# FFN up-projection weight sums: one of the per-chunk DMA accumulations kept on each of two slots, the other two sums moved to the vector engine, with new slot order, release points and semaphore counts

A Trainium2 kernel in raw Bass, reviewed for correctness before it was run.

## The reference

~~~python
import jax, jax.numpy as jnp
from jax import lax
import numpy as np
D_MODEL = 2048
BATCH = 1
SEQ = 512
DEPTH = 1
CHUNK = 64
N_BRANCH = 4
BRANCH_W = D_MODEL // 4
GMLP_BLOCK = 128
GMLP_GROUPS = 4
GMLP_GW = BRANCH_W // GMLP_GROUPS
HEAD_DIM = 64
N_Q_HEADS = BRANCH_W // HEAD_DIM
N_KV_HEADS = 2
Q_PER_KV = N_Q_HEADS // N_KV_HEADS
WINDOW = 128
WIN_CHUNKS = WINDOW // CHUNK
POOL_WINDOWS = (2, 4, 8, 16)
POOL_GROUPS = 4
POOL_GW = BRANCH_W // POOL_GROUPS
POOL_OUT_GW = D_MODEL // POOL_GROUPS
CONV_W = 31
D_FF = -(-8 * D_MODEL // (3 * 256)) * 256
IN_A = 2 * BRANCH_W
IN_B_Q = N_Q_HEADS * HEAD_DIM
IN_B_KV = N_KV_HEADS * HEAD_DIM
IN_B = IN_B_Q + 2 * IN_B_KV
IN_C = BRANCH_W
IN_D = 2 * BRANCH_W
D_IN = IN_A + IN_B + IN_C + IN_D
NEG = float(np.finfo(np.float32).min)
kernel_name = "hybrid_gated_parallel_mixers_chunk_causal"
def rms_norm(x, g, eps=1e-6):
    xf = x.astype(jnp.float32)
    y = xf * lax.rsqrt(jnp.mean(xf * xf, axis=-1, keepdims=True) + eps)
    return (y * g.astype(jnp.float32)).astype(x.dtype)
def layer_norm(x, g, b, eps=1e-5):
    xf = x.astype(jnp.float32)
    mu = jnp.mean(xf, axis=-1, keepdims=True)
    var = jnp.mean(jnp.square(xf - mu), axis=-1, keepdims=True)
    y = (xf - mu) * lax.rsqrt(var + eps)
    return (y * g.astype(jnp.float32) + b.astype(jnp.float32)).astype(x.dtype)
def shift_chunks(t, s):
    if s == 0:
        return t
    return jnp.concatenate([jnp.zeros_like(t[:, :s]), t[:, :-s]], axis=1)
def gmlp_mixer(za, v_g, v_b, w_s, b_s):
    B, S, _ = za.shape
    z = jax.nn.gelu(za, approximate=False)
    u, v = z[..., :BRANCH_W], z[..., BRANCH_W:]
    v = layer_norm(v, v_g, v_b)
    vb = v.reshape(B, S // GMLP_BLOCK, GMLP_BLOCK, GMLP_GROUPS, GMLP_GW)
    pos_chunk = jnp.arange(GMLP_BLOCK) // CHUNK
    mask = pos_chunk[:, None] >= pos_chunk[None, :]
    ws = jnp.where(mask[None], w_s, 0.0)
    sv = jnp.einsum('gij,bnjgc->bnigc', ws, vb) + b_s.T[None, None, :, :, None]
    return u * sv.reshape(B, S, BRANCH_W)
def sliding_window_attention(q, k, v, sinks):
    B, S, _ = q.shape
    nC = S // CHUNK
    q = q.reshape(B, nC, CHUNK, N_KV_HEADS, Q_PER_KV, HEAD_DIM)
    k = k.reshape(B, nC, CHUNK, N_KV_HEADS, HEAD_DIM)
    v = v.reshape(B, nC, CHUNK, N_KV_HEADS, HEAD_DIM)
    shifts = range(WIN_CHUNKS - 1, -1, -1)
    kb = jnp.concatenate([shift_chunks(k, s) for s in shifts], axis=2)
    vb = jnp.concatenate([shift_chunks(v, s) for s in shifts], axis=2)
    scores = jnp.einsum('bnqkgd,bnjkd->bnkgqj', q, kb).astype(jnp.float32) * (HEAD_DIM ** -0.5)
    slot_shift = (WIN_CHUNKS - 1) - jnp.arange(WINDOW) // CHUNK
    valid = jnp.arange(nC)[:, None] >= slot_shift[None, :]
    scores = jnp.where(valid[None, :, None, None, None, :], scores, NEG)
    sink = jnp.broadcast_to(sinks.astype(jnp.float32).reshape(1, 1, N_KV_HEADS, Q_PER_KV, 1, 1),
                            scores.shape[:-1] + (1,))
    p = jax.nn.softmax(jnp.concatenate([scores, sink], axis=-1), axis=-1)[..., :WINDOW]
    o = jnp.einsum('bnkgqj,bnjkd->bnqkgd', p.astype(v.dtype), vb)
    return o.reshape(B, S, BRANCH_W)
def multiscale_pool(xc, w_map, scale):
    B, S, _ = xc.shape
    xg = xc.reshape(B, S, POOL_GROUPS, POOL_GW).astype(jnp.float32)
    cs = jnp.pad(jnp.cumsum(xg, axis=1), ((0, 0), (1, 0), (0, 0), (0, 0)))
    t = jnp.arange(S)
    outs = []
    for g, w in enumerate(POOL_WINDOWS):
        upper = cs[:, 1:, g]
        lower = jnp.pad(cs[:, :S + 1 - w, g], ((0, 0), (w - 1, 0), (0, 0)))
        cnt = jnp.minimum(t + 1, w).astype(jnp.float32)[None, :, None]
        outs.append((upper - lower) / cnt - xg[:, :, g])
    pooled = jnp.stack(outs, axis=2).astype(xc.dtype)
    y = jnp.einsum('bsgc,gcd->bsgd', pooled, w_map).reshape(B, S, D_MODEL)
    return y * scale
def conformer_conv(zd, w_dw, b_dw, ln_g, ln_b, w_pw):
    a, gate = zd[..., :BRANCH_W], zd[..., BRANCH_W:]
    y = a * jax.nn.sigmoid(gate)
    y = lax.conv_general_dilated(y, w_dw[:, None, :], window_strides=(1,),
                                 padding=[(CONV_W - 1, 0)],
                                 dimension_numbers=('NWC', 'WIO', 'NWC'),
                                 feature_group_count=BRANCH_W) + b_dw
    y = jax.nn.silu(layer_norm(y, ln_g, ln_b))
    return y @ w_pw
def setup_inputs(seed: int = 0) -> dict:
    key = jax.random.key(seed)
    ks = jax.random.split(key, 32)
    L, D = DEPTH, D_MODEL
    def nrm(k, shape, scale):
        return jax.random.normal(k, shape, jnp.float32) * scale
    def gain(k, shape):
        return 1.0 + nrm(k, shape, 0.05)
    return {
        "x": nrm(ks[0], (BATCH, SEQ, D), 1.0),
        "norm_mix_pre": gain(ks[1], (L, D)),
        "norm_mix_post": gain(ks[2], (L, D)),
        "norm_ffn_pre": gain(ks[3], (L, D)),
        "norm_ffn_post": gain(ks[4], (L, D)),
        "w_in": nrm(ks[5], (L, D, D_IN), D ** -0.5),
        "a_vnorm_g": gain(ks[6], (L, BRANCH_W)),
        "a_vnorm_b": nrm(ks[7], (L, BRANCH_W), 0.02),
        "a_w_s": nrm(ks[8], (L, GMLP_GROUPS, GMLP_BLOCK, GMLP_BLOCK), GMLP_BLOCK ** -0.5),
        "a_b_s": gain(ks[9], (L, GMLP_GROUPS, GMLP_BLOCK)),
        "a_w_out": nrm(ks[10], (L, BRANCH_W, D), BRANCH_W ** -0.5),
        "b_sinks": nrm(ks[11], (L, N_Q_HEADS), 0.5),
        "b_w_out": nrm(ks[12], (L, BRANCH_W, D), BRANCH_W ** -0.5),
        "c_w_map": nrm(ks[13], (L, POOL_GROUPS, POOL_GW, POOL_OUT_GW), POOL_GW ** -0.5),
        "c_scale": gain(ks[14], (L, D)),
        "d_w_dw": nrm(ks[15], (L, CONV_W, BRANCH_W), CONV_W ** -0.5),
        "d_b_dw": nrm(ks[16], (L, BRANCH_W), 0.02),
        "d_ln_g": gain(ks[17], (L, BRANCH_W)),
        "d_ln_b": nrm(ks[18], (L, BRANCH_W), 0.02),
        "d_w_out": nrm(ks[19], (L, BRANCH_W, D), BRANCH_W ** -0.5),
        "w_gate": nrm(ks[20], (L, N_BRANCH, D, D), D ** -0.5),
        "b_gate": nrm(ks[21], (L, N_BRANCH, D), 0.02),
        "w_o": nrm(ks[22], (L, D, D), D ** -0.5),
        "w_ffn_in": nrm(ks[23], (L, D, 2 * D_FF), D ** -0.5),
        "w_ffn_out": nrm(ks[24], (L, D_FF, D), D_FF ** -0.5),
    }
def reference(x, norm_mix_pre, norm_mix_post, norm_ffn_pre, norm_ffn_post, w_in,
              a_vnorm_g, a_vnorm_b, a_w_s, a_b_s, a_w_out, b_sinks, b_w_out,
              c_w_map, c_scale, d_w_dw, d_b_dw, d_ln_g, d_ln_b, d_w_out,
              w_gate, b_gate, w_o, w_ffn_in, w_ffn_out):
    o_b = IN_A
    o_c = o_b + IN_B
    o_d = o_c + IN_C
    for l in range(DEPTH):
        h = rms_norm(x, norm_mix_pre[l])
        z = h @ w_in[l]
        za, zb, zc, zd = z[..., :o_b], z[..., o_b:o_c], z[..., o_c:o_d], z[..., o_d:]
        q = zb[..., :IN_B_Q]
        k = zb[..., IN_B_Q:IN_B_Q + IN_B_KV]
        v = zb[..., IN_B_Q + IN_B_KV:]
        y_a = gmlp_mixer(za, a_vnorm_g[l], a_vnorm_b[l], a_w_s[l], a_b_s[l]) @ a_w_out[l]
        y_b = sliding_window_attention(q, k, v, b_sinks[l]) @ b_w_out[l]
        y_c = multiscale_pool(zc, c_w_map[l], c_scale[l])
        y_d = conformer_conv(zd, d_w_dw[l], d_b_dw[l], d_ln_g[l], d_ln_b[l], d_w_out[l])
        merged = jax.nn.sigmoid(h @ w_gate[l, 0] + b_gate[l, 0]) * y_a
        merged = merged + jax.nn.sigmoid(h @ w_gate[l, 1] + b_gate[l, 1]) * y_b
        merged = merged + jax.nn.sigmoid(h @ w_gate[l, 2] + b_gate[l, 2]) * y_c
        merged = merged + jax.nn.sigmoid(h @ w_gate[l, 3] + b_gate[l, 3]) * y_d
        x = x + rms_norm(merged @ w_o[l], norm_mix_post[l])
        h2 = rms_norm(x, norm_ffn_pre[l])
        gu = h2 @ w_ffn_in[l]
        f = (jax.nn.silu(gu[..., :D_FF]) * gu[..., D_FF:]) @ w_ffn_out[l]
        x = x + rms_norm(f, norm_ffn_post[l])
    return x
_drawn_inputs = setup_inputs
def setup_inputs(seed=0):
    import zlib
    import numpy as np
    out = dict(_drawn_inputs(seed))
    spreads = {}
    factors = {'a_vnorm_g': 3.343,
     'a_vnorm_b': 8.0,
     'a_b_s': 3.03,
     'b_sinks': 8.0,
     'd_b_dw': 3.766,
     'd_ln_g': 2.732,
     'd_ln_b': 8.0,
     'b_gate': 8.0}
    for name, (base, spread) in spreads.items():
        noise = np.random.default_rng([zlib.crc32(name.encode()), seed]).standard_normal(out[name].shape)
        drawn = base * np.exp(spread * noise) if base else spread * noise
        out[name] = __import__('jax').numpy.asarray(drawn.astype(out[name].dtype))
    for name, factor in factors.items():
        out[name] = (out[name] * factor).astype(out[name].dtype)
    return out
~~~

## The kernel before

This version passed the check below.

Parts that the change does not touch are left out, as marked.

~~~python
from contextlib import ExitStack
import numpy as np
import concourse.bass as bass
from concourse import mybir
F32 = mybir.dt.float32
F16 = mybir.dt.float16
I32 = mybir.dt.int32
ALU = mybir.AluOpType
ACT = mybir.ActivationFunctionType
AX = mybir.AxisListType
P = 128
D = 2048
S = 512
HS = S // 2
KT = D // P
KP = KT // 2
BW = 512
BT = BW // P
NB = S // P
DFF = 5632
FT = DFF // P
FP = FT // 2
HD = 64
CONV_W = 31
POOL_WINDOWS = (2, 4, 8, 16)
CHUNK = 64
RMS_EPS, LN_EPS = 1e-6, 1e-5
MASKED = -1e30
DVE_ADDS = ((6, 10, 2, 0), (7, 12, 4, 0))
POOL_ADDS = ((0, 0, 4, 1), (1, 4, 4, 1), (3, 12, 4, 1), (5, 4, 4, 0))
PE_ADDS = ((2, 8, 2, 1), (2, 10, 2, 1), (4, 0, 2, 0), (4, 2, 2, 0), (6, 8, 2, 0))
PE_BANKS = (2, 3, 4, 5, 0)
SUM_BANK, RINV_BANK = (1, 0), (7, 6)
FFN_TURNS = 10
FFN_BANK = (0, 2, 4, 0)
GATE_BANK = (0, 0, 2, 0)
WSCALE = 256.0
UNSCALE = 1.0 / WSCALE
UW = KP * P
STAGES, RING = 8, 4
SU = 7
N_IN = 13
PAIRS = KT // 2
C_D, C_B, C_AV, C_AU, C_C = 0, 4, 7, 9, 11
BRANCHES = (3, 1, 0, 2)
PLAIN_O, PLAIN_FFN = 2, 4
PIECES = (8, 7, 7)
PIECE_AT = (0, 8, 15)
NX = len(PIECES) * PAIRS
U_G0 = 4 * N_IN
U_G = U_G0 + 4 * 5
GU = 4 * (SU + 1)
U_O = U_G + (PAIRS - 1) * GU
O_UNIT = [U_O + 4 * c if c < PLAIN_O else U_O + 4 * PLAIN_O + SU * (c - PLAIN_O) + max(0, c - PAIRS + 5) for c in range(PAIRS)]
E_UNIT = [O_UNIT[c] - 1 for c in range(PAIRS - 4, PAIRS)]
U_F = O_UNIT[PAIRS - 1] + SU
U_FS = U_F + 4 * (PLAIN_FFN - 1)
U_X = U_FS + SU * (FT - PLAIN_FFN)
U_END = U_X + SU * NX
Q_X = 4 * N_IN + 20 * PAIRS + 4 * PAIRS + 4 * FT
CS_G, CS_O = 0, 4 * (PAIRS - 1)
CS_F = CS_O + PAIRS - PLAIN_O
CS_X = CS_F + FT - PLAIN_FFN
E_G, E_O = N_IN, N_IN + 4
E_F = E_O + PAIRS
UNIT_AT, UNIT_W, UNIT_SUMS, FREED = [], [], [], []
def plain_units(widths):
    for w in widths:
        FREED.append(len(UNIT_AT) + 1)
        UNIT_AT.append(len(FREED) - 1)
        UNIT_W.append(w)
        UNIT_SUMS.append(0)
def strassen_units(cs, width=UW, order=range(7)):
    u, q = len(UNIT_AT), len(FREED)
    UNIT_AT.extend([(q, q + 2, q + 2, q, q + 1, q + 3, q + 3)[i] for i in order])
    UNIT_SUMS.extend([(0, 0, 4 * cs + 2, 4 * cs + 3, 4 * cs + 1, 0, 4 * cs + 4)[i] for i in order])
    UNIT_W.extend((width,) * SU)
    FREED.extend((u + 4, u + 5, u + 7, u + 7))
def added_units(width=UW):
    u, q = len(UNIT_AT), len(FREED)
    UNIT_AT.extend((q + 1, q + 3, q, q + 3, q + 1, q + 2, q + 3))
    UNIT_SUMS.extend((0,) * SU)
    UNIT_W.extend((width,) * SU)
    FREED.extend((u + 3, u + 5, u + 6, u + 7))
for _ in range(N_IN):
    plain_units((UW,) * 4)
for b in BRANCHES:
    plain_units((UW,) * 4 + ((2 * P,) if b == 2 else (UW,)))
for jj in range(1, PAIRS):
    for j, b in enumerate(BRANCHES):
        strassen_units(CS_G + 4 * (jj - 1) + j)
        plain_units((2 * P,) if b == 2 else (UW,))
for _ in range(PLAIN_O):
    plain_units((UW,) * 4)
for c in range(PLAIN_O, PAIRS):
    if c >= PAIRS - 4:
        plain_units((UW,))
    assert len(UNIT_AT) == O_UNIT[c]
    strassen_units(CS_O + c - PLAIN_O)
assert len(UNIT_AT) == U_F
for _ in range(PLAIN_FFN - 1):
    plain_units((UW,) * 4)
for c in range(FT - PLAIN_FFN):
    added_units()
assert len(UNIT_AT) == U_X and len(FREED) == Q_X
for n in range(NX - 1):
    strassen_units(CS_F + n, PIECES[n % 3] * P)
strassen_units(CS_F + NX - 1, PIECES[-1] * P, (0, 1, 2, 4, 5, 3, 6))
assert len(UNIT_AT) == U_END
X_SLOTS = (4, 5, 6, 7, 0)
SLOT, PREV, LANDS = [], [], []
for q in range(len(FREED)):
    slot = q % STAGES if q < Q_X else X_SLOTS[(q - Q_X) % 5]
    had = [r for r in range(max(0, q - 2 * STAGES), q) if SLOT[r] == slot]
    SLOT.append(slot)
    PREV.append(had[-1] if had else None)
    LANDS.append(16 + (LANDS[had[-1]] if had else 0))
DONE = [None] * U_END
FIRST_FFN = [(E_UNIT + [U_F + i for i in range(4)])[n] for n in (0, 4, 1, 5, 2, 3, 6, 7)]
for n, u in enumerate([u for u in range(U_F) if u not in E_UNIT] + FIRST_FFN + list(range(U_F + 4, U_END))):
    DONE[u] = n + 1
RING_UNITS = [u for u in range(U_END) if u not in E_UNIT]
WSLOT, WPREV = {u: n % RING for n, u in enumerate(RING_UNITS)}, dict(zip(RING_UNITS[RING:], RING_UNITS))
V_PRE, V_POST, V_FPRE, V_FPOST, V_CS = 0, KT, 2 * KT, 3 * KT, 4 * KT
V_BG = 5 * KT
V_DW = V_BG + 4 * KT
V_DB = V_DW + CONV_W * BT
V_LG = V_DB + BT
V_LB = V_LG + BT
NV = V_LB + BT
R_VG, R_VB, R_BS, R_SK = 0, BW, 2 * BW, 3 * BW
NR = 3 * BW + 8
HALF0, HALF1 = slice(0, 64), slice(64, 128)
SQ_SLOT = (0, 1, 2, 3, 1, 2, 3, 1)
SCORES_AT, NORMALIZE_AT, PROBS_AT, HEADS_AT = (15, 17, 20, 23), (15, 18, 21, 24), (16, 19, 22, 25), (17, 20, 23, 26)
# ... lines 136 to 145 left out
def block_program(nc, x, w_in, w_gate, w_branch, w_c, w_o, w_ffn_in, w_ffn_out, vecs_d, rows_d, ws_d,
                  out, x2_spill, t_spill, y_spill):
    with ExitStack() as ctx:
        def sb(name, shape, dt):
            return ctx.enter_context(nc.sbuf_tensor(name, shape, dt))
        def sem(name):
            return ctx.enter_context(nc.semaphore(name))
        K2 = KT * S
        b2 = BT * S
        stage = sb("stage", [P, STAGES, UW], F32)
        wq = sb("wq", [P, RING, 2, UW], F16)
        region_t = sb("region_t", [P, K2], F32)
        region_f = sb("region_f", [P, K2 + K2 + K2 // 2 + K2], F32)
# ... lines 159 to 180 left out
        H, O, E, X = 0, K2, 2 * K2, 2 * K2 + K2 // 2
        SET = "p (h r i l s) -> p h r i l s"
# ... lines 183 to 197 left out
        E_UP = E + NR + BT * P + 2 * P
# ... lines 199 to 214 left out
        FREE = FP * 3 * HS
# ... lines 216 to 242 left out
        psum = ctx.enter_context(nc.psum_tensor("psum", [P, 8, S], F32))
# ... lines 244 to 247 left out
        Y_BANK = 6
# ... lines 249 to 305 left out
        def _(sp):
            def load(q, src, width=UW):
                if PREV[q] is not None:
                    sp.wait_ge(lo_ready, FREED[PREV[q]])
                sp.dma_start(stage[:, SLOT[q], 0:width], src).then_inc(landed[SLOT[q]], 16)
            sp.dma_start(vecs[:, :], vecs_d).then_inc(vecs_landed, 16)
            for i in range(PAIRS):
# ... lines 313 to 367 left out
            sp.wait_ge(t_spilled, 16 * PIECE_AT[2])
            sp.wait_ge(unit_done, U_FS)
            bring_sums(1, 3)
            load_x(1, 0)
# ... lines 372 to 397 left out
            def bring_x2(r, u):
# ... lines 399 to 401 left out
                sp.dma_start(x2b[:, r // 2, some, :], x2_spill[:, r // 2, some, :]).then_inc(x2_landed[r], 16)
            for n in range(3, NX):
                u = U_X + SU * (n - 1)
                for j in range(4):
                    load_x(n, j)
                    if n % 3 == 1 and j == 2:
                        c = n // 3 - 1
                        sp.wait_ge(y_kept, 2 * c + 2)
                        sp.dma_start(y_spill[:, 2 * c:2 * c + 2, :], cb).then_inc(y_spilled, 16)
                        if n == NX - 2:
                            bring_x2(3, u + 1)
                    if n == NX - 1 and j == 0:
                        bring_x2(1, u - SU + 2)
                        bring_x2(2, u - SU + 3)
                        bring_x2(0, u - SU + 4)
            sp.wait_ge(unit_done, DONE[U_END - 2 * SU - 1])
            sp.wait_ge(y_spilled, 16 * (PAIRS - 1))
            sp.dma_start(ffn[:, 0:12, :], y_spill[:, 0:12, :]).then_inc(y_landed[0], 16)
            sp.wait_ge(unit_done, DONE[U_END - SU - 1])
            sp.dma_start(ffn[:, 12:14, :], y_spill[:, 12:14, :]).then_inc(y_landed[1], 16)
            def store(first, n, half):
# ... lines 423 to 441 left out
        def _(pool):
# ... lines 443 to 445 left out
            nc.gpsimd.memset(mask, 0.0).then_inc(pool_step, 1)
            pool.wait_ge(pool_step, step.up())
            nc.gpsimd.memset(mask[HALF0, 0:CHUNK], MASKED).then_inc(consts_ready, 1)
            nc.gpsimd.memset(mask[HALF0, 3 * CHUNK:4 * CHUNK], MASKED).then_inc(consts_ready, 1)
            pool.wait_ge(consts_ready, 3)
            nc.gpsimd.memset(mask[HALF1, 0:2 * CHUNK], MASKED).then_inc(consts_ready, 1)
            pool.wait_ge(consts_ready, 4)
            pool.wait_ge(ident_zero, 1)
            nc.gpsimd.affine_select(out=ident[:, :], in_=ident[:, :], compare_op=ALU.not_equal, fill=1.0,
                                    base=0, pattern=[[-1, P]], channel_multiplier=1).then_inc(ident_ready, 1)
            nc.gpsimd.iota(posi[:, :], [[1, 16]], base=1, channel_multiplier=0).then_inc(posi_ready, 1)
            pool.wait_ge(ws_landed, 16)
            pool.wait_ge(ident_ready, 1)
            pool.wait_ge(posi_ready, 1)
            nc.gpsimd.memset(wst[HALF1, :, 0:CHUNK], 0.0).then_inc(wst_masked, 1)
            pool.wait_ge(wst_masked, 1)
            for i in range(BT):
                pool.wait_ge(gate_open, i + 1)
                nc.gpsimd.tensor_tensor(glu[:, i, :], squares[:, 2 * (i % 2), :], squares[:, 2 * (i % 2) + 1, :],
                                        ALU.mult).then_inc(glu_ready, 1)
            pool.wait_ge(evicted1, C_C + 2)
            for g in range(BT):
                if g >= 2:
                    pool.wait_ge(win_used, g - 1)
                src = c_x[:, g, :]
                for k in range(g + 1):
                    d = 1 << k
                    dst = squares[:, 2 * (g % 2) + (g - k) % 2, :]
                    nc.gpsimd.tensor_copy(dst[:, 0:d], src[:, 0:d]).then_inc(pool_step, 1)
                    step.up()
                    last = nc.gpsimd.tensor_tensor(dst[:, d:S], src[:, d:S], src[:, 0:S - d], ALU.add)
                    last.then_inc(pool_step, 1)
                    pool.wait_ge(pool_step, step.up())
                    src = dst
                pool.wait_ge(posi_ready, 2)
                nc.gpsimd.tensor_tensor(src[:, 0:16], src[:, 0:16], poolfix[:, g, :], ALU.mult).then_inc(win_ready, 1)
            def add_quarter(c, u, i, done):
                q = UNIT_AT[u]
                nc.gpsimd.dma_start(stage[:, SLOT[q], :], w_ffn_in[4 * c + i], accum_op=ALU.add).then_inc(done, 16)
            def sum_cd(c):
                u = U_FS + SU * (c - PLAIN_FFN) + 1
                q = UNIT_AT[u]
                pool.wait_ge(landed[SLOT[q]], LANDS[q])
                add_quarter(c, u, 0, cd_added)
            def add_quarters():
                sum_cd(PLAIN_FFN)
                for c in range(PLAIN_FFN, FT):
                    u = U_FS + SU * (c - PLAIN_FFN)
                    pool.wait_ge(lo_ready, u + 1)
                    add_quarter(c, u + 4, 3, quarters_added)
                    pool.wait_ge(lo_ready, u + 2)
                    add_quarter(c, u + 3, 1, quarters_added)
                    pool.wait_ge(lo_ready, u + 4)
                    add_quarter(c, u + 6, 2, quarters_added)
                    if c + 1 < FT:
                        sum_cd(c + 1)
            for phase in range(2):
                if phase == 1:
                    pool.wait_ge(osum_ready, 1)
                    nc.gpsimd.memset(std[:, :], 0.0).then_inc(pool_step, 1)
                    pool.wait_ge(pool_step, step.up())
                    for b in range(PAIRS):
                        pool.wait_ge(sq_ready, b + 1)
                        nc.gpsimd.tensor_tensor(std[:, :], std[:, :], squares[:, 2 * (b % 2), :], ALU.add).then_inc(pool_step, 1)
                        pool.wait_ge(pool_step, step.up())
                        nc.gpsimd.tensor_tensor(std[:, :], std[:, :], squares[:, 2 * (b % 2) + 1, :], ALU.add).then_inc(x2sq_used, 1)
                        pool.wait_ge(x2sq_used, b + 1)
                    add_quarters()
                if phase == 0:
                    pool.wait_ge(m_lo, KT)
                else:
                    pool.wait_ge(sum_ready, 2)
                nc.gpsimd.memset(std[:, :], 0.0).then_inc(pool_step, 1)
                pool.wait_ge(pool_step, step.up())
                for p in range(PAIRS):
                    for t in range(2):
                        if p == PAIRS - 1 and t + phase > 0:
                            break
                        pool.wait_ge(osq_ready, 2 * PAIRS * phase + 2 * p + t + 1)
                        src = squares[:, t, :] if phase == 0 and p < PLAIN_O else o_square
                        nc.gpsimd.tensor_tensor(std[:, :], std[:, :], src, ALU.add).then_inc(osq_used, 1)
                        pool.wait_ge(osq_used, (2 * PAIRS - 1) * phase + 2 * p + t + 1)
            for r in range(4):
                pool.wait_ge(x2_landed[r], 16)
            for i, first, n, half in POOL_ADDS:
                pool.wait_ge(y_scaled, i + 1)
                some = x2_part(first, n, half)
                nc.gpsimd.tensor_tensor(some, some, part(ffn, first, n, half), ALU.add).then_inc(y_pool, 1)
        @block.scalar
        def _(act):
            def hi(u):
                q = UNIT_AT[u]
                c, i = (u - U_FS) // SU, (u - U_FS) % SU
                if UNIT_SUMS[u]:
                    act.wait_ge(sums_made, UNIT_SUMS[u])
                elif U_FS <= u < U_X and i == 1:
                    act.wait_ge(cd_added, 16 * (c + 1))
                elif U_FS <= u < U_X and i in (3, 4, 6):
                    act.wait_ge(quarters_added, 48 * c + (48 if i == 6 else 32))
                else:
                    act.wait_ge(landed[SLOT[q]], LANDS[q])
                if u in E_UNIT:
                    dst = wq_e[:, E_UNIT.index(u), 0, 0:UNIT_W[u]]
                elif 4 <= u < 8:
                    dst = wq_t[:, u - 4, 0, 0:UNIT_W[u]]
                else:
                    dst = wq[:, WSLOT[u], 0, 0:UNIT_W[u]]
                    if u >= RING:
                        act.wait_ge(unit_done, DONE[WPREV[u]])
                nc.scalar.activation(dst, stage[:, SLOT[q], 0:UNIT_W[u]], ACT.Copy, scale=WSCALE).then_inc(hi_ready, 1)
            def hi_chunk(n):
                for q in range(4 * n, 4 * n + 4):
                    act.wait_ge(landed[q % STAGES], 16 * (q // STAGES + 1))
                act.wait_ge(unit_done, DONE[4 * (n - 2) + 3])
                dst = (wq_t if n % 2 else wq)[:, :, 0, :]
                nc.scalar.activation(dst, stage[:, 4 * (n % 2):4 * (n % 2) + 4, :], ACT.Copy, scale=WSCALE).then_inc(hi_ready, 4)
            def mean_root(src, n, eps, done, value, ready):
                act.wait_ge(done, value)
# ... lines 564 to 900 left out
            def keep_p1(c):
                act.wait_ge(unit_done, DONE[U_X + SU * (3 * c + 2) + 4])
                if c >= 1:
                    act.wait_ge(y_made, 2 * c)
# ... lines 905 to 912 left out
            def x_piece(n):
# ... lines 914 to 925 left out
                if n % 3 == 2:
                    keep_p1(c)
                if n + 1 < NX:
                    hi(u + 8)
                    hi(u + 9)
                if n % 3 == 2:
                    y_tile(c, 1)
                if n + 1 < NX:
                    hi(u + 10)
                if n % 3 == 2:
# ... lines 936 to 947 left out
            def last_piece():
                c, u = PAIRS - 1, U_END - SU
                hi(u + 4)
                hi(u + 5)
# ... lines 952 to 964 left out
            load_sqrt_table()
            for n in range(1, NX - 1):
                x_piece(n)
            last_piece()
# ... lines 969 to 973 left out
        def _(dve):
            step, adds = Count(), Count()
            V = nc.vector
            def lo(u):
                q, w = UNIT_AT[u], UNIT_W[u]
                if u in E_UNIT:
                    slot = wq_e[:, E_UNIT.index(u)]
                elif 4 <= u < 8:
                    slot = wq_t[:, u - 4]
                else:
                    slot = wq[:, WSLOT[u]]
                dve.wait_ge(hi_ready, u + 1)
                V.scalar_tensor_tensor(out=slot[:, 1, 0:w], in0=stage[:, SLOT[q], 0:w], scalar=WSCALE,
                                       in1=slot[:, 0, 0:w], op0=ALU.mult, op1=ALU.subtract).then_inc(lo_ready, 1)
            def lo_chunk(n):
                slots = wq_t if n % 2 else wq
                dve.wait_ge(hi_ready, 4 * n + 4)
                V.scalar_tensor_tensor(out=slots[:, :, 1, :], in0=stage[:, 4 * (n % 2):4 * (n % 2) + 4, :], scalar=WSCALE,
                                       in1=slots[:, :, 0, :], op0=ALU.mult, op1=ALU.subtract).then_inc(lo_ready, 4)
            def quarters(u):
                return [stage[:, SLOT[UNIT_AT[u] + i], 0:UNIT_W[u]] for i in range(4)]
            def make_s3(u, cs):
                a, c, d, b = quarters(u)
                for q in (UNIT_AT[u], UNIT_AT[u] + 1):
                    dve.wait_ge(landed[SLOT[q]], LANDS[q])
                V.tensor_tensor(c, a, c, ALU.subtract).then_inc(sums_made, 1)
            def make_s2(u, cs):
                a, c, d, b = quarters(u)
                dve.wait_ge(lo_ready, u + 2)
                dve.wait_ge(sums_made, 4 * cs + 1)
                V.tensor_tensor(d, d, c, ALU.subtract).then_inc(sums_made, 1)
            def make_s1(u, cs):
                a, c, d, b = quarters(u)
                dve.wait_ge(sums_made, 4 * cs + 2)
                V.tensor_tensor(a, a, d, ALU.add).then_inc(sums_made, 1)
            def make_s4(u, cs):
                a, c, d, b = quarters(u)
                dve.wait_ge(lo_ready, u + 6)
                V.tensor_tensor(b, b, d, ALU.subtract).then_inc(sums_made, 1)
            def c22_c21(u, cs):
                dve.wait_ge(unit_done, DONE[u + 3])
                dve.wait_ge(copied, 3 * cs + 3)
                V.tensor_tensor(cb[:, 1, 0:HS], psum[:, Q3, 0:HS], copies[:, 2, :], ALU.add).then_inc(c_read, 1)
                V.tensor_tensor(cb[:, 1, HS:S], psum[:, Q2, 0:HS], copies[:, 2, :], ALU.add).then_inc(c_read, 1)
            def c12_c11(u, cs):
                dve.wait_ge(unit_done, DONE[u + 6])
                V.tensor_tensor(cb[:, 0, :].rearrange("p (h s) -> p h s", h=2), psum[:, Q3:Q4 + 1, 0:HS],
                                copies[:, 0:2, :], ALU.add).then_inc(c_read, 1)
            def sum_halves_signed(t):
                V.tensor_tensor(t[:, 2, :], t[:, 2, :], t[:, 0, :], ALU.subtract).then_inc(dve_step, 1)
                dve.wait_ge(dve_step, step.up())
                V.tensor_tensor(t[:, 0, :], t[:, 1, :], t[:, 0, :], ALU.subtract).then_inc(dve_step, 1)
                dve.wait_ge(dve_step, step.up())
                V.scalar_tensor_tensor(out=t[:, 1, :], in0=t[:, 2, :], scalar=-1.0, in1=t[:, 1, :],
                                       op0=ALU.mult, op1=ALU.subtract).then_inc(dve_step, 1)
                dve.wait_ge(dve_step, step.up())
                V.scalar_tensor_tensor(out=t[:, 3, :], in0=t[:, 1, :], scalar=-1.0, in1=t[:, 3, :],
                                       op0=ALU.mult, op1=ALU.subtract).then_inc(t_made, 1)
            def sum_halves(t):
                V.tensor_tensor(t[:, 2, :], t[:, 0, :], t[:, 2, :], ALU.subtract).then_inc(dve_step, 1)
                dve.wait_ge(dve_step, step.up())
                V.tensor_tensor(t[:, 0, :], t[:, 1, :], t[:, 0, :], ALU.subtract).then_inc(dve_step, 1)
                dve.wait_ge(dve_step, step.up())
                V.tensor_tensor(t[:, 1, :], t[:, 1, :], t[:, 2, :], ALU.subtract).then_inc(dve_step, 1)
# ... lines 1038 to 1106 left out
            def evict(n, t):
                dve.wait_ge(unit_done, DONE[4 * n + (2 * t + 1 if n else 3)])
                if n < C_B:
                    if n >= 2:
                        dve.wait_ge(glu_ready, n - 1)
                    dst = squares[:, 2 * (n % 2) + t, :]
                elif 2 * (n - C_B) + t <= BT:
                    i = 2 * (n - C_B) + t
                    dve.wait_ge(glu_ready, BT)
# ... lines 1116 to 1525 left out
            def f_product(c):
                if c < PLAIN_FFN:
                    dve.wait_ge(unit_done, DONE[U_F + 4 * c - 1 if c else E_UNIT[3]])
                    up = psum[:, FFN_BANK[c] + 1, :]
                else:
                    dve.wait_ge(c_read, 3 * (CS_F + c - PLAIN_FFN) + 2)
                    up = cb[:, 1, :]
                dve.wait_ge(f_silu, c + 1)
# ... lines 1534 to 1536 left out
                V.scalar_tensor_tensor(out=f_pair[c // 2 % 2][:, at_:at_ + 2, :], in0=up.rearrange("p (h s) -> p h s", h=2),
                                       scalar=fscale[:, 1:2] if c < PLAIN_FFN else fscale[:, 2:3], in1=cb[:, 0, :].rearrange("p (h s) -> p h s", h=2),
                                       op0=ALU.mult, op1=ALU.mult).then_inc(f_ready, 1)
            def f_low(i):
# ... lines 1541 to 1603 left out
            lo(u + 5)
            f_sum(0)
            x_low(5)
            lo(u + 6)
            x_sums(6)
            f_sums_low(0)
            x_low(6)
            evict_ffn(2)
            x_sums(7)
            lo(u + 7)
            f_product(2)
            x_low(7)
            lo(u + 8)
            lo(u + 9)
            lo(u + 10)
            lo(u + 11)
            evict_ffn(3)
            def ffn_chunk(c):
                u, cs = U_FS + SU * (c - PLAIN_FFN), CS_F + c - PLAIN_FFN
                lo(u + 4)
                lo(u + 5)
                if c % 2:
                    f_sum_4(c // 2 - 1)
                f_product(c - 1)
                lo(u + 6)
                if c + 1 == FT:
                    make_s3(U_X, CS_F)
                lo(u + 7)
                dve.wait_ge(f_ready, c)
                c22_c21(u, cs)
                if c % 2:
                    f_sums_low(c // 2 - 1)
                else:
                    f_low(c // 2 - 1)
                lo(u + 8)
                if c + 1 == FT:
                    make_s2(U_X, CS_F)
                    make_s1(U_X, CS_F)
                lo(u + 9)
                if c % 2 == 0:
                    f_sum_321(c // 2 - 1)
                c12_c11(u, cs)
                dve.wait_ge(c_read, 3 * cs + 3)
                V.tensor_tensor(cb[:, 0, :], cb[:, 0, :], rinv_sb[:, :], ALU.mult).then_inc(f_gate, 1)
                lo(u + 10)
            for c in range(PLAIN_FFN, FT):
                ffn_chunk(c)
            def y_sums(c, part):
                b = 4 * (c % 2)
                if part == 0:
                    dve.wait_ge(unit_done, DONE[U_X + SU * (3 * c + 2) + 4])
                    dve.wait_ge(p1_kept, c + 1)
                    V.tensor_tensor(copies[:, 0, :], psum[:, b, HS:S], copies[:, 1, :], ALU.add).then_inc(dve_step, 1)
                    dve.wait_ge(dve_step, step.up())
                    V.tensor_tensor(copies[:, 2, :], psum[:, b + 2, 0:HS], copies[:, 0, :], ALU.add).then_inc(dve_step, 1)
                    V.tensor_tensor(copies[:, 0, :], psum[:, b + 1, 0:HS], copies[:, 0, :], ALU.add).then_inc(dve_step, 1)
                    step.up()
                    dve.wait_ge(dve_step, step.up())
                    if c >= 1:
                        dve.wait_ge(y_spilled, 16 * c)
                    V.tensor_tensor(cb[:, 1, :].rearrange("p (h s) -> p h s", h=2),
                                    psum[:, b + 1, :].rearrange("p (h s) -> p h s", h=2),
                                    copies[:, 2, :].unsqueeze(1).to_broadcast([P, 2, HS]), ALU.add).then_inc(y_made, 1)
                else:
                    dve.wait_ge(unit_done, DONE[U_X + SU * (3 * c + 2) + 6])
                    V.tensor_tensor(cb[:, 0, :].rearrange("p (h s) -> p h s", h=2),
                                    psum[:, b + 3, :].rearrange("p (h s) -> p h s", h=2),
                                    copies[:, 0:2, :], ALU.add).then_inc(y_made, 1)
            def x_piece(n):
                u, cs = U_X + SU * n, CS_F + n
                following = (u + SU, cs + 1) if n + 1 < NX else None
                lo(u + 4)
                lo(u + 5)
                make_s4(u, cs)
                if n == 0:
                    f_product(FT - 1)
                if following:
                    make_s3(*following)
                lo(u + 6)
                if n == 0:
                    f_low(FP - 1)
                    f_sum(FP - 1)
                if following:
                    lo(u + 7)
                if n == 0:
                    f_sums_low(FP - 1)
                if n % 3 == 2:
                    y_sums(n // 3, 0)
                if following:
                    lo(u + 8)
                    make_s2(*following)
                    make_s1(*following)
                    lo(u + 9)
                if n % 3 == 2:
                    y_sums(n // 3, 1)
                if following:
                    lo(u + 10)
            def last_piece():
                c, u, cs, b = PAIRS - 1, U_END - SU, CS_F + NX - 1, 4 * ((PAIRS - 1) % 2)
                lo(u + 4)
                lo(u + 5)
                make_s4(u, cs)
                lo(u + 6)
                dve.wait_ge(unit_done, DONE[u + 2])
                dve.wait_ge(p1_kept, c + 1)
                V.tensor_tensor(copies[:, 0, :], psum[:, b, HS:S], copies[:, 1, :], ALU.add).then_inc(dve_step, 1)
                dve.wait_ge(unit_done, DONE[u + 3])
                dve.wait_ge(dve_step, step.up())
                V.tensor_tensor(copies[:, 2, :], psum[:, b + 2, 0:HS], copies[:, 0, :], ALU.add).then_inc(dve_step, 1)
                dve.wait_ge(dve_step, step.up())
                dve.wait_ge(y_spilled, 16 * c)
                V.tensor_tensor(cb[:, 1, HS:S], psum[:, b + 1, HS:S], copies[:, 2, :], ALU.add).then_inc(y_made, 1)
                dve.wait_ge(unit_done, DONE[u + 4])
                V.tensor_tensor(cb[:, 0, HS:S], psum[:, b + 3, HS:S], copies[:, 1, :], ALU.add).then_inc(y_made, 1)
# ... lines 1718 to 1741 left out
            def add_x2(i):
# ... lines 1743 to 1745 left out
                V.tensor_tensor(x2_part(first, n, half), x2_part(first, n, half), part(ffn, first, n, half),
                                ALU.add).then_inc(y_dve, 1)
            for n in range(NX - 1):
                x_piece(n)
            last_piece()
# ... lines 1751 to 1758 left out
        def _(pe):
# ... lines 1760 to 2079 left out
            def half_product(u, bank, half, n, x, first, last):
                to = psum[:, bank, half * HS:half * HS + HS]
                w = wq[:, WSLOT[u]]
                for i in range(n):
                    xi = x(i)
                    mm(to, w[:, 0, i * P:i * P + P], xi[:, 0, :], start=first and i == 0, stop=False, skip_group_check=True)
                    mm(to, w[:, 0, i * P:i * P + P], xi[:, 1, :], start=False, stop=False, skip_group_check=True)
                    done = mm(to, w[:, 1, i * P:i * P + P], xi[:, 0, :], start=False, stop=last and i == n - 1,
                              skip_group_check=True)
                done.then_inc(unit_done, 1)
            def x_piece(n):
                c, p = n // 3, n % 3
                u, b, pairs, k = U_X + SU * n, 4 * (c % 2), PIECES[p], PIECE_AT[p]
                def inputs(j, of):
                    pe.wait_ge(lo_ready, u + j + 1)
                    if c == 0 and of in (0, 1, 2, 3):
                        pe.wait_ge(t_back[p][of], 16 * len(sums_at(p, of)))
                if c == 0:
                    pe.wait_ge(f_lo, k + pairs)
                if n == 0:
                    pe.wait_ge(f_ready, PLAIN_FFN)
                if p == 0 and c >= 2:
                    pe.wait_ge(y_made, 2 * c - 2)
                inputs(0, None)
# ... lines 2104 to 2118 left out
            def last_piece():
                c, u, b, pairs, k = PAIRS - 1, U_END - SU, 4 * ((PAIRS - 1) % 2), PIECES[2], PIECE_AT[2]
                pe.wait_ge(lo_ready, u + 1)
                half_product(u, b, 0, pairs, lambda i: f[:, k + i, 0], False, True)
# ... lines 2123 to 2142 left out
                for i in range(pairs):
                    if i == pairs // 2:
                        spread_half(1)
                    for w_part, x_part in ((0, 0), (0, 1), (1, 0)):
                        last = mm(psum[:, b + 3, 0:HS], wq[:, WSLOT[u + 6]][:, w_part, i * P:i * P + P], f[:, k + i, 1, x_part, :],
                                  start=False, stop=i == pairs - 1 and w_part == 1, skip_group_check=True)
                last.then_inc(unit_done, 1)
            def bring_x2(i):
# ... lines 2151 to 2154 left out
            def add_y(i):
                step_, first, n, half = PE_ADDS[i]
                pe.wait_ge(y_scaled, step_ + 1)
                mm(psum[:, PE_BANKS[i], :].rearrange("p (k s) -> p k s", k=n), ident[:, :], part(ffn, first, n, half),
                   start=False, stop=True).then_inc(y_sum, 1)
            for n in range(NX - 1):
                x_piece(n)
            last_piece()
# ... lines 2163 to 2165 left out
            bring_x2(1)
            spread_half(0)
            bring_x2(2)
            bring_x2(3)
            for i in range(4):
                add_y(i)
            bring_x2(4)
            add_y(4)
def _halves(w):
    w = w.reshape(KP, 2, P, -1, 2, P)
    return np.ascontiguousarray(w.transpose(3, 4, 1, 2, 0, 5)).reshape(-1, 4, P, UW)
def _by_k(w):
    w = w.reshape(4, 4, P, -1, 2, P)
    return np.ascontiguousarray(w.transpose(3, 0, 2, 1, 4, 5)).reshape(-1, 4, P, UW)
STRASSEN_ORDER = [0, 2, 3, 1]
ADDED_ORDER = [3, 0, 1, 2]
def kernel(**inputs):
    from concourse import bacc
    from concourse.bass_utils import run_bass_kernel_spmd
    a = {k: np.asarray(v) for k, v in inputs.items()}
    cols = np.arange
    o_b, o_c, o_d = 2 * BW, 2 * BW + 768, 2 * BW + 768 + BW
    order = [np.r_[o_d + i * P:o_d + i * P + P, o_d + BW + i * P:o_d + BW + i * P + P] for i in range(BT)]
    heads = np.concatenate([np.r_[p * HD:p * HD + HD, (p + 4) * HD:(p + 4) * HD + HD] for p in range(4)])
    order += [o_b + heads, cols(o_b + BW, o_c), cols(BW, 2 * BW), cols(0, BW), cols(o_c, o_d)]
    order = np.concatenate(order)
    proj = a["w_in"][0]
    w_in = np.concatenate([_by_k(proj[:, order[:2 * P]]), _halves(proj[:, order[2 * P:]])]).reshape(-1, P, UW)
    w_gate = np.stack([_halves(a["w_gate"][0, b]) for b in BRANCHES], axis=1)
    w_gate[1:] = w_gate[1:, :, STRASSEN_ORDER]
    w_branch = np.stack([a[n][0][r].reshape(BT, P, PAIRS, 2 * P).transpose(2, 1, 0, 3).reshape(PAIRS, P, UW)
                         for n, r in (("d_w_out", cols(BW)), ("b_w_out", heads), ("a_w_out", cols(BW)))], axis=1)
    w_c = a["c_w_map"][0].reshape(BT, P, 2, 2 * P).transpose(0, 2, 1, 3).reshape(PAIRS, P, 2 * P)
    w_o = _halves(a["w_o"][0])
    w_o[PLAIN_O:] = w_o[PLAIN_O:, STRASSEN_ORDER]
    w_o = w_o.reshape(-1, P, UW)
    gu = np.concatenate([np.r_[j * P:j * P + P, DFF + j * P:DFF + j * P + P] for j in range(FT)])
    up = a["w_ffn_in"][0][:, gu]
    w_ffn_in = _halves(up)
    w_ffn_in[PLAIN_FFN:] = w_ffn_in[PLAIN_FFN:, ADDED_ORDER]
    w_ffn_in[:2] = _by_k(up[:, :4 * P])
    w_ffn_in = w_ffn_in.reshape(-1, P, UW)
    down = a["w_ffn_out"][0].reshape(FP, 2, P, PAIRS, 2, P).transpose(3, 2, 4, 1, 0, 5).reshape(PAIRS, P, 4, FP, P)
    w_ffn_out = np.concatenate([down[:, :, STRASSEN_ORDER, k:k + n].reshape(PAIRS, P, -1)
                                for k, n in zip(PIECE_AT, PIECES)], axis=2)
    def by_tile(v):
        return v.reshape(-1, P).T
# ... lines 2213 to 2223 left out
    args = [nc.dram_tensor(n, v.shape, mybir.dt.from_np(v.dtype), kind="ExternalInput").ap() for n, v in arrays.items()]
    out = nc.dram_tensor("out_t", (P, 2, KT, HS), F32, kind="ExternalOutput").ap()
    x2_spill = nc.dram_tensor("x2_spill", (P, 2, KT, HS), F32).ap()
    t_spill = nc.dram_tensor("t_spill", (P, 4, FP, HS), F32).ap()
    y_spill = nc.dram_tensor("y_spill", (P, KT, S), F32).ap()
# ... lines 2229 to 2233 left out
~~~

## The change

Each seven-product FFN chunk needs the weight combinations c+d, a+c, a+c+d and a+b+c+d. The earlier version built all of them with four accumulating DMAs that read quarters again from DRAM. This version keeps two accumulating DMAs (c+d and a+c) and lets the vector engine build a+c+d and a+b+c+d in place with `make_acd` and `make_abcd`, which cuts DRAM traffic. Quarter order, unit-to-slot mapping, release points and the `sums_made` numbering that the down-projection inherits are moved to match.

~~~diff
--- before.py
+++ after.py
@@ -75,14 +75,14 @@
     UNIT_AT.extend([(q, q + 2, q + 2, q, q + 1, q + 3, q + 3)[i] for i in order])
     UNIT_SUMS.extend([(0, 0, 4 * cs + 2, 4 * cs + 3, 4 * cs + 1, 0, 4 * cs + 4)[i] for i in order])
     UNIT_W.extend((width,) * SU)
     FREED.extend((u + 4, u + 5, u + 7, u + 7))
-def added_units(width=UW):
+def added_units(half_sums, width=UW):
     u, q = len(UNIT_AT), len(FREED)
-    UNIT_AT.extend((q + 1, q + 3, q, q + 3, q + 1, q + 2, q + 3))
-    UNIT_SUMS.extend((0,) * SU)
+    UNIT_AT.extend((q + 1, q, q + 2, q + 2, q + 1, q + 3, q + 3))
+    UNIT_SUMS.extend((0, 0, 0, 2 * half_sums + 1, 0, 0, 2 * half_sums + 2))
     UNIT_W.extend((width,) * SU)
-    FREED.extend((u + 3, u + 5, u + 6, u + 7))
+    FREED.extend((u + 2, u + 5, u + 7, u + 7))
 for _ in range(N_IN):
     plain_units((UW,) * 4)
 for b in BRANCHES:
     plain_units((UW,) * 4 + ((2 * P,) if b == 2 else (UW,)))
@@ -100,13 +100,13 @@
 assert len(UNIT_AT) == U_F
 for _ in range(PLAIN_FFN - 1):
     plain_units((UW,) * 4)
 for c in range(FT - PLAIN_FFN):
-    added_units()
+    added_units(2 * CS_F + c)
 assert len(UNIT_AT) == U_X and len(FREED) == Q_X
 for n in range(NX - 1):
-    strassen_units(CS_F + n, PIECES[n % 3] * P)
-strassen_units(CS_F + NX - 1, PIECES[-1] * P, (0, 1, 2, 4, 5, 3, 6))
+    strassen_units(CS_F + 20 + n, PIECES[n % 3] * P)
+strassen_units(CS_F + 20 + NX - 1, PIECES[-1] * P, (0, 1, 2, 4, 5, 3, 6))
 assert len(UNIT_AT) == U_END
 X_SLOTS = (4, 5, 6, 7, 0)
 SLOT, PREV, LANDS = [], [], []
 for q in range(len(FREED)):
@@ -485,19 +485,15 @@
             def sum_cd(c):
                 u = U_FS + SU * (c - PLAIN_FFN) + 1
                 q = UNIT_AT[u]
                 pool.wait_ge(landed[SLOT[q]], LANDS[q])
-                add_quarter(c, u, 0, cd_added)
+                add_quarter(c, u, 2, cd_added)
             def add_quarters():
                 sum_cd(PLAIN_FFN)
                 for c in range(PLAIN_FFN, FT):
                     u = U_FS + SU * (c - PLAIN_FFN)
                     pool.wait_ge(lo_ready, u + 1)
-                    add_quarter(c, u + 4, 3, quarters_added)
-                    pool.wait_ge(lo_ready, u + 2)
-                    add_quarter(c, u + 3, 1, quarters_added)
-                    pool.wait_ge(lo_ready, u + 4)
-                    add_quarter(c, u + 6, 2, quarters_added)
+                    add_quarter(c, u + 4, 0, quarters_added)
                     if c + 1 < FT:
                         sum_cd(c + 1)
             for phase in range(2):
                 if phase == 1:
@@ -539,10 +535,10 @@
                 if UNIT_SUMS[u]:
                     act.wait_ge(sums_made, UNIT_SUMS[u])
                 elif U_FS <= u < U_X and i == 1:
                     act.wait_ge(cd_added, 16 * (c + 1))
-                elif U_FS <= u < U_X and i in (3, 4, 6):
-                    act.wait_ge(quarters_added, 48 * c + (48 if i == 6 else 32))
+                elif U_FS <= u < U_X and i == 4:
+                    act.wait_ge(quarters_added, 16 * (c + 1))
                 else:
                     act.wait_ge(landed[SLOT[q]], LANDS[q])
                 if u in E_UNIT:
                     dst = wq_e[:, E_UNIT.index(u), 0, 0:UNIT_W[u]]
@@ -1018,8 +1014,20 @@
             def c12_c11(u, cs):
                 dve.wait_ge(unit_done, DONE[u + 6])
                 V.tensor_tensor(cb[:, 0, :].rearrange("p (h s) -> p h s", h=2), psum[:, Q3:Q4 + 1, 0:HS],
                                 copies[:, 0:2, :], ALU.add).then_inc(c_read, 1)
+            def make_acd(c):
+                u = U_FS + SU * (c - PLAIN_FFN)
+                first, third = stage[:, SLOT[UNIT_AT[u]], :], stage[:, SLOT[UNIT_AT[u + 2]], :]
+                dve.wait_ge(lo_ready, u + 3)
+                dve.wait_ge(quarters_added, 16 * (c - PLAIN_FFN + 1))
+                V.tensor_tensor(third, third, first, ALU.add).then_inc(sums_made, 1)
+            def make_abcd(c):
+                u = U_FS + SU * (c - PLAIN_FFN)
+                third, fourth = stage[:, SLOT[UNIT_AT[u + 2]], :], stage[:, SLOT[UNIT_AT[u + 5]], :]
+                dve.wait_ge(lo_ready, u + 6)
+                dve.wait_ge(sums_made, UNIT_SUMS[u + 3])
+                V.tensor_tensor(fourth, fourth, third, ALU.add).then_inc(sums_made, 1)
             def sum_halves_signed(t):
                 V.tensor_tensor(t[:, 2, :], t[:, 2, :], t[:, 0, :], ALU.subtract).then_inc(dve_step, 1)
                 dve.wait_ge(dve_step, step.up())
                 V.tensor_tensor(t[:, 0, :], t[:, 1, :], t[:, 0, :], ALU.subtract).then_inc(dve_step, 1)
@@ -1615,20 +1623,22 @@
             x_low(7)
             lo(u + 8)
             lo(u + 9)
             lo(u + 10)
+            make_acd(PLAIN_FFN)
             lo(u + 11)
             evict_ffn(3)
             def ffn_chunk(c):
                 u, cs = U_FS + SU * (c - PLAIN_FFN), CS_F + c - PLAIN_FFN
                 lo(u + 4)
                 lo(u + 5)
+                make_abcd(c)
                 if c % 2:
                     f_sum_4(c // 2 - 1)
                 f_product(c - 1)
                 lo(u + 6)
                 if c + 1 == FT:
-                    make_s3(U_X, CS_F)
+                    make_s3(U_X, CS_F + 20)
                 lo(u + 7)
                 dve.wait_ge(f_ready, c)
                 c22_c21(u, cs)
                 if c % 2:
@@ -1636,11 +1646,13 @@
                 else:
                     f_low(c // 2 - 1)
                 lo(u + 8)
                 if c + 1 == FT:
-                    make_s2(U_X, CS_F)
-                    make_s1(U_X, CS_F)
+                    make_s2(U_X, CS_F + 20)
+                    make_s1(U_X, CS_F + 20)
                 lo(u + 9)
+                if c + 1 < FT:
+                    make_acd(c + 1)
                 if c % 2 == 0:
                     f_sum_321(c // 2 - 1)
                 c12_c11(u, cs)
                 dve.wait_ge(c_read, 3 * cs + 3)
@@ -1669,9 +1681,9 @@
                     V.tensor_tensor(cb[:, 0, :].rearrange("p (h s) -> p h s", h=2),
                                     psum[:, b + 3, :].rearrange("p (h s) -> p h s", h=2),
                                     copies[:, 0:2, :], ALU.add).then_inc(y_made, 1)
             def x_piece(n):
-                u, cs = U_X + SU * n, CS_F + n
+                u, cs = U_X + SU * n, CS_F + 20 + n
                 following = (u + SU, cs + 1) if n + 1 < NX else None
                 lo(u + 4)
                 lo(u + 5)
                 make_s4(u, cs)
@@ -1698,9 +1710,9 @@
                     y_sums(n // 3, 1)
                 if following:
                     lo(u + 10)
             def last_piece():
-                c, u, cs, b = PAIRS - 1, U_END - SU, CS_F + NX - 1, 4 * ((PAIRS - 1) % 2)
+                c, u, cs, b = PAIRS - 1, U_END - SU, CS_F + 20 + NX - 1, 4 * ((PAIRS - 1) % 2)
                 lo(u + 4)
                 lo(u + 5)
                 make_s4(u, cs)
                 lo(u + 6)
@@ -2177,9 +2189,9 @@
 def _by_k(w):
     w = w.reshape(4, 4, P, -1, 2, P)
     return np.ascontiguousarray(w.transpose(3, 0, 2, 1, 4, 5)).reshape(-1, 4, P, UW)
 STRASSEN_ORDER = [0, 2, 3, 1]
-ADDED_ORDER = [3, 0, 1, 2]
+ADDED_ORDER = [2, 0, 3, 1]
 def kernel(**inputs):
     from concourse import bacc
     from concourse.bass_utils import run_bass_kernel_spmd
     a = {k: np.asarray(v) for k, v in inputs.items()}
~~~

## The check

The check is the build for the chip, then a run in the instruction-level simulator with its race detector on. The run must end, and the outputs must be finite and agree with the reference within bounds. The ways it can end:

A. it passes
B. a data race: two accesses to the same memory (SBUF, PSUM or DRAM) that nothing orders, a PSUM bank conflict among them
C. a semaphore race: a wait that different increments can meet, or an increment or clear that is not ordered with a wait and can change what the wait sees
D. deadlock or hang: instructions wait on each other for ever, whether the build finds the cycle, the simulator stops, or the run times out
E. NaN or inf turns up in an output or on the way
F. wrong values: finite, but they differ from the reference by more than the check allows
G. a read of memory that was never written or still holds another tile's data, or an access out of bounds
H. the build refuses the kernel: no space, an operand or instruction that the hardware rules do not allow, or a check of the builder such as low-precision accumulation
I. the chip stops the program with an error

## The review, before the run

**Values.** `ADDED_ORDER = [2, 0, 3, 1]` puts c, a, d, b in slots q..q+3, if loads go in index order; the old tables are consistent under the same reading.
- Unit 0 is slot q+1 = a, unit 1 is q + quarter 2 = c+d, and unit 2 is q+2 = d.
- Unit 3 is d + (a+c), unit 4 is a + quarter 0 = a+c, unit 5 is b, and unit 6 is b + (a+c+d).

These are the same seven operands as before, in fp32, so F looks closed.

**`sums_made`.** The gate and O chunks make 4·34 = 136 increments. FFN chunk c (from 0) uses 137+2c and 138+2c, ending at 216 = 4·54. The X pieces start at cs = `CS_F + 20` = 54, so the first wait is 217. DVE order is acd(4), abcd(4), acd(5), …, abcd(43), then `make_s3(U_X, CS_F + 20)`, which matches. DVE is the only visible incrementer.

**Slots.**
- Slot q is last read by `lo(u+1)` and freed at u+2.
- Slot q+1 is read by `make_acd` before `lo(u+3)` and by `lo(u+4)`, and freed at u+5.
- Slot q+2 is read by `make_abcd`, and unit 6 waits on that sum, so u+7 is right.
- Slot q+3 is freed at u+7.

The in-place writes wait for `lo_ready` u+3 and u+6, and `lo` follows `hi`. These are safe.

**`quarters_added`.** There is one DMA per chunk. The next is issued after `lo_ready` reaches the next chunk's unit 0. By then `hi(u+4)` and `make_acd` have both consumed the previous count. This is safe.

**Deadlock.** `hi(u+10)` now needs `make_acd(c+1)`, which sits after `c22_c21` on DVE. Before, it needed a DMA gated by `lo(u+8)`, also after `c22_c21`. `make_abcd` waits only on DVE's own earlier work. No new cycle is visible.

**Pool end.** Pool leaves `add_quarters` at the last chunk's u+1 instead of u+4. The `std` memset still waits for `sum_ready` 2. Uses of stage slots 1 to 3 after the FFN are not shown, which leaves a small risk.

**Least trusted: `cd_added`.** `sum_cd(c)` and `sum_cd(c+1)` add 16 each to the same semaphore, and ACT waits at the intermediate value with `act.wait_ge(cd_added, 16 * (c + 1))`.

In the old loop, Pool waited for `lo_ready` u+2 and u+4 before `sum_cd(c+1)`. Unit 1's `lo` follows `hi(u+1)`, which had already waited for chunk c's `cd_added`. So the first DMA was finished and its wait passed before the second was issued.

The new loop keeps only `pool.wait_ge(lo_ready, u + 1)`, which is unit 0. `hi(u)` comes before `hi(u+1)` on ACT, so unit 0 says nothing about `cd_added`.

The other gate, `landed` for chunk c+1's slot q, does not help. That load waits only for chunk c-1's unit 1, because eight slots hold two chunks. Waiting on chunk c's `add_quarter` is not done on Pool either.

So with `cd_added` at 0, both chunk 4's and chunk 5's accumulations may be outstanding. ACT's wait for 16 can then be met by chunk 5's increments, or by a mix of both. The Trainium skill's DMA page states that DMAs on one queue have no completion order, and that two in flight on one semaphore can pass a wait early.

In practice a chunk of PE work probably separates the two, so the values would likely come out right. An ordering-based detector would still object. The kernel elsewhere gives in-flight DMAs separate semaphores (`landed[SLOT[q]]`, `x2_landed[r]`, `y_landed[0]` and `[1]`). The pass hinges on whether the detector treats one Pool queue's completions as ordered.

Chances: A 0.33, B 0.04, C 0.53, D 0.03, E 0.01, F 0.03, G 0.01, H 0.01, I 0.01.

Forecast: C.

## The result

The version failed with a semaphore race.

~~~text
SemaphoreRace: Pool (I-1382) increments semaphore 153:cd_added from 16 to 32 and is not ordered after Activation (I-3391)'s wait for it >= 16, which can be met by Pool (I-1378) (incremented it to 16) and also by this update: on hardware the wait may pass after either.
~~~

## The repair

A later version passed the same check. Against the failing version:

~~~diff
--- before.py
+++ after.py
@@ -487,18 +487,19 @@
                 q = UNIT_AT[u]
                 pool.wait_ge(landed[SLOT[q]], LANDS[q])
                 add_quarter(c, u, 2, cd_added)
             def add_quarters():
                 sum_cd(PLAIN_FFN)
                 for c in range(PLAIN_FFN, FT):
                     u = U_FS + SU * (c - PLAIN_FFN)
                     pool.wait_ge(lo_ready, u + 1)
                     add_quarter(c, u + 4, 0, quarters_added)
+                    pool.wait_ge(lo_ready, u + 2)
                     if c + 1 < FT:
                         sum_cd(c + 1)
             for phase in range(2):
                 if phase == 1:
                     pool.wait_ge(osum_ready, 1)
                     nc.gpsimd.memset(std[:, :], 0.0).then_inc(pool_step, 1)
                     pool.wait_ge(pool_step, step.up())
                     for b in range(PAIRS):
                         pool.wait_ge(sq_ready, b + 1)
~~~

## Why

**The fault.** Every c+d accumulation raises the same semaphore: `add_quarter(c, u, 2, cd_added)` ends in `.then_inc(done, 16)`. For unit 1 of each seven-product FFN chunk, ACT waits at an exact intermediate count, `act.wait_ge(cd_added, 16 * (c + 1))`. That is sound only if the next chunk's accumulation cannot be issued until this chunk's full 16 has arrived; the message puts it that the next increment is not ordered after this wait and can meet it too.

**Order on Pool.** In the printed lines only `sum_cd` raises `cd_added`. The call before the loop, `sum_cd(PLAIN_FFN)`, is chunk 4 and takes it from 0 to 16. The loop trip for chunk 4 then runs `pool.wait_ge(lo_ready, u + 1)`, issues `add_quarter(c, u + 4, 0, quarters_added)`, and calls `sum_cd(c + 1)`. That is chunk 5, the step from 16 to 32. These are the two Pool increments in the message.

**What the remaining waits prove.** Inside `hi`, chunk 4 is `c = 0`, so its unit 1 waits for `cd_added` >= 16. `lo_ready` >= u + 1 shows only that `lo(u)` finished, hence `hi(u)`. ACT may still be at or before the wait in `hi(u + 1)`.

The other gate, `pool.wait_ge(landed[SLOT[q]], LANDS[q])` for chunk 5's first quarter, does not involve chunk 4's sum. With `STAGES` = 8 and four quarters per chunk, that slot was last held by the first quarter of the last plain group. It was freed after that quarter's own `lo`. No visible wait therefore places the second increment after ACT's wait, which is the tool's complaint.

**Why the earlier version passed.** Its loop held `pool.wait_ge(lo_ready, u + 2)` and `pool.wait_ge(lo_ready, u + 4)` ahead of the DMAs into units u + 3 and u + 6. These also held back `sum_cd(c + 1)`. When those two DMAs moved to the vector engine as sums, their waits were deleted with them.

**The repair.** It adds one line, `pool.wait_ge(lo_ready, u + 2)`, before `sum_cd(c + 1)`.
- The count u + 2 is reached by `lo(u + 1)`.
- That operation first waits for `hi_ready` >= u + 2.
- `hi(u + 1)` provides that increment, after its own wait on `cd_added`.

The chain runs from ACT's wait to ACT's conversion, to DVE's `lo`, to Pool, and then to the next DMA. This is a cure and not a silencing. The first accumulation must have delivered its full 16 before the second is issued, so two are never outstanding on `cd_added`. On the last trip the line guards no further `sum_cd`.

The rest of the change is untouched by the repair and passes in the repaired version. That covers the new quarter order, the `FREED` values, the `sums_made` numbering with `CS_F + 20`, `make_acd`, `make_abcd`, and one `quarters_added` DMA per chunk. `quarters_added` needed no extra wait. Its next DMA follows the next chunk's unit 0, and by then `hi(u + 4)` and `make_acd` have passed their waits.

**Not settled.** The message reports the missing order, not a wrong number. Whether the failing version's outputs would have agreed with the reference was not run to a verdict. Giving `cd_added` two alternating semaphores would be another approach (not run).

## On a chip

It could do harm on a chip: the Trainium skill's DMA page says two in-flight DMAs sharing one semaphore can satisfy a wait before the first has fully landed, and reports stale data from this on trn2. Here ACT would then convert a c+d quarter whose accumulation is still partial, which could give silently wrong weights for that product. The window needs one chunk's accumulation (chunk 4's in the reported pair) to be still unfinished when the next chunk's has been issued, and no chip run is shown.

## The review in hindsight

The review forecast C and named the semaphore, the two chunks and the deleted waits. The deciding step was: "The new loop keeps only `pool.wait_ge(lo_ready, u + 1)`, which is unit 0. `hi(u)` comes before `hi(u+1)` on ACT, so unit 0 says nothing about `cd_added`." It then checked the second gate, `landed`, before concluding.

One detail is loose. "That load waits only for chunk c-1's unit 1" does not fit the pair that raced. For chunk 5's first slot, eight quarters back is the last plain group, freed by `FREED.append(len(UNIT_AT) + 1)`. The conclusion is the same.

The doubt it left open was "whether the detector treats one Pool queue's completions as ordered". The run answers it: both increments come from Pool and the race was still reported. The rule the review itself cited, that DMAs on one queue have no completion order, already pointed there and would have supported a firmer chance than 0.53.

## What to carry to other kernels

When a change deletes work from an issuing engine's loop, list the waits deleted with it and ask what else each one ordered; a wait written for one DMA may have been the only thing pacing another. For a semaphore that counts DMAs and is waited on with `wait_ge` at intermediate values, trace a chain from a passed wait for that count, the consumer's or another engine's (the issuer's own included), to the issue of the next increment. Issue from the same queue is not such a chain: the run above reported a race on a wait that two Pool increments could meet, and the Trainium skill's DMA page says one queue gives no completion order.
